# A change to a kernel

A Trainium2 kernel in Tile. Each change is traced through the code before it is run; then its result is given, and at the end why.

## The inputs

From the reference program:

~~~python
D_MODEL = 1024
BATCH = 1
SEQ = 256
DEPTH = 1
N_HEADS = 8
HEAD_DIM = D_MODEL // N_HEADS
ATTN_WIDTH = N_HEADS * HEAD_DIM
CONV_WIDTH = D_MODEL
CONV_KERNEL = 31
MOBA_BLOCK = 256
MOBA_TOPK = 3
Q_CHUNK = 64
D_FF = -(-8 * D_MODEL // (3 * 256)) * 256
EPS = 1e-6
IN_SPLITS = (CONV_WIDTH, CONV_WIDTH, ATTN_WIDTH, ATTN_WIDTH, ATTN_WIDTH, D_MODEL, D_MODEL)
IN_WIDTH = sum(IN_SPLITS)
kernel_name = 'hybrid_conformer_conv_moba_swiglu'
_first_inputs = setup_inputs
_narrow_inputs = setup_inputs
_drawn_inputs = setup_inputs
def setup_inputs(seed: int = 0) -> dict:
    key = jax.random.key(seed)
    ks = jax.random.split(key, 20)
    f32 = jnp.float32
    def nrm(k, shape, fan_in):
        return jax.random.normal(k, shape, f32) * (fan_in ** -0.5)
    def gain(k, shape):
        return 1.0 + 0.01 * jax.random.normal(k, shape, f32)
    def bias(k, shape):
        return 0.01 * jax.random.normal(k, shape, f32)
    return {
        'x': jax.random.normal(ks[0], (BATCH, SEQ, D_MODEL), f32),
        'norm1_g': gain(ks[1], (DEPTH, D_MODEL)),
        'w_in': nrm(ks[2], (DEPTH, D_MODEL, IN_WIDTH), D_MODEL),
        'dw_w': nrm(ks[3], (DEPTH, CONV_KERNEL, CONV_WIDTH), CONV_KERNEL),
        'dw_b': bias(ks[4], (DEPTH, CONV_WIDTH)),
        'conv_ln_g': gain(ks[5], (DEPTH, CONV_WIDTH)),
        'conv_ln_b': bias(ks[6], (DEPTH, CONV_WIDTH)),
        'w_conv_out': nrm(ks[7], (DEPTH, CONV_WIDTH, D_MODEL), CONV_WIDTH),
        'q_norm_g': gain(ks[8], (DEPTH, HEAD_DIM)),
        'k_norm_g': gain(ks[9], (DEPTH, HEAD_DIM)),
        'w_attn_out': nrm(ks[10], (DEPTH, ATTN_WIDTH, D_MODEL), ATTN_WIDTH),
        'w_out': nrm(ks[11], (DEPTH, D_MODEL, D_MODEL), D_MODEL),
        'norm2_g': gain(ks[12], (DEPTH, D_MODEL)),
        'w_ffn_gate': nrm(ks[13], (DEPTH, D_MODEL, D_FF), D_MODEL),
        'w_ffn_up': nrm(ks[14], (DEPTH, D_MODEL, D_FF), D_MODEL),
        'w_ffn_down': nrm(ks[15], (DEPTH, D_FF, D_MODEL), D_FF),
    }
def setup_inputs(seed=0):
    import zlib
    import numpy as np
    out = dict(_first_inputs(seed))
    spreads = {}
    factors = {'norm1_g': 8.0,
     'dw_b': 7.615,
     'conv_ln_g': 8.0,
     'conv_ln_b': 8.0,
     'q_norm_g': 8.0,
     'k_norm_g': 8.0,
     'norm2_g': 8.0}
    for name, (base, spread) in spreads.items():
        noise = np.random.default_rng([zlib.crc32(name.encode()), seed]).standard_normal(out[name].shape)
        drawn = base * np.exp(spread * noise) if base else spread * noise
        out[name] = __import__('jax').numpy.asarray(drawn.astype(out[name].dtype))
    for name, factor in factors.items():
        out[name] = (out[name] * factor).astype(out[name].dtype)
    return out
def setup_inputs(seed=0):
    out = dict(_narrow_inputs(seed))
    wider = {'dw_b': 4.81, 'conv_ln_g': 7.59, 'conv_ln_b': 7.52, 'norm2_g': 4.64}
    for name, times in wider.items():
        mean = out[name].mean()
        out[name] = (mean + times * (out[name] - mean)).astype(out[name].dtype)
    return out
def setup_inputs(seed=0):
    import zlib
    import numpy as np
    out = dict(_drawn_inputs(seed))
    spreads = {}
    factors = {}
    for name, (base, spread) in spreads.items():
        noise = np.random.default_rng([zlib.crc32(name.encode()), seed]).standard_normal(out[name].shape)
        drawn = base * np.exp(spread * noise) if base else spread * noise
        out[name] = __import__('jax').numpy.asarray(drawn.astype(out[name].dtype))
    for name, factor in factors.items():
        out[name] = (out[name] * factor).astype(out[name].dtype)
    return out
~~~

## The kernel

This version passes the check below.

~~~python
from collections import defaultdict
from contextlib import ExitStack
import concourse.bass as bass
import concourse.tile as tile
from concourse import mybir
from concourse.masks import make_identity
from concourse._compat import with_exitstack
F32 = mybir.dt.float32
F32R = mybir.dt.float32r
BF16 = mybir.dt.bfloat16
AF = mybir.ActivationFunctionType
ALU = mybir.AluOpType
PSUM = bass.MemoryType.PSUM
P = 128
D = 1024
S = 256
T = S // P
H = 8
KC = 31
FF = 2816
KD = D // P
KF = FF // P
CW = 512
G = 2
EPS = 1e-6
BIG = 1e30
N_DW = KD * KC
C_DB, C_LG, C_LB, C_G2 = (KD * i for i in range(4))
C_QG = 4 * KD
C_KG = C_QG + 1
C_DW = C_KG + 1
N_PAR = C_DW + N_DW
RAW_BUFS = 5
POOL_FROM, POOL_TO = 12, 60
POOL_EVERY = 2
SPL_BUFS = 8
AHEAD = 6
HEAD_STEP = (0, 3, 6, 9)
SLOT = 2.6
LOW_PART = 1.14
TAP = 0.4
TAP_ALONE = 0.53
LAG = 1.0
REFILL = 2
LEAD = 12
WARM = 10
XG = 16
TABLE_SLOT = 57
class Chunk:
    def __init__(self, name, w, lhs, nk, done):
        self.name, self.w, self.lhs, self.nk, self.done = name, w, lhs, nk, done
        self.acc = None
@with_exitstack
def hybrid_block(ctx: ExitStack, tc: tile.TileContext, x, xT, par, w_in, w_co, w_ao, w_o, w_gu, w_dn, out):
    nc = tc.nc
    cst = ctx.enter_context(tc.tile_pool(name="cst", bufs=1))
    wp = ctx.enter_context(tc.tile_pool(name="wp", bufs=1))
    t8 = ctx.enter_context(tc.tile_pool(name="t8", bufs=2))
    sm = ctx.enter_context(tc.tile_pool(name="sm", bufs=2))
    ps = ctx.enter_context(tc.tile_pool(name="ps", bufs=1, space=PSUM))
    early = ctx.enter_context(ExitStack())
    ea = early.enter_context(tc.tile_pool(name="ea", bufs=1))
    ctx.enter_context(tc.manual_schedule())
    def bank(name, *shape):
        return ps.tile([P, *shape], F32, tag="tr", bufs=2, name=name)
    slots = []
    pre, jobs, post, late = (defaultdict(list) for _ in range(4))
    busy = defaultdict(int)
    pe_side, dve_side = defaultdict(float), defaultdict(float)
    def add(*chunks):
        n = chunks[0].nk // G
        parts = [range(n)] if len(chunks) == 1 else [range(n // 2), range(n // 2, n)]
        for part in parts:
            for c in chunks:
                slots.extend((c, g) for g in part)
    raw, hi, lo = {}, {}, {}
    at = {"dma": 0, "split": 0}
    def parts(i):
        return [slice(j, j + 1) for j in range(G)] if i < 3 else [slice(0, G)]
    def stream_dma(upto):
        while at["dma"] < min(upto, len(slots)):
            i = at["dma"]
            c, g = slots[i]
            raw[i] = wp.tile([P, G, CW], F32, tag="raw", bufs=RAW_BUFS, name=f"raw{i}")
            for part in parts(i):
                if i == 0:
                    load_x(part.start, part.stop)
                (nc.sync if i or part.start else nc.scalar).dma_start(raw[i][:, part, :], c.w[g][:, part, :])
                between(i, part)
            at["dma"] += 1
    def on_pool(i):
        return POOL_FROM <= i < POOL_TO and i % POOL_EVERY == POOL_EVERY - 1
    def stream_split(upto):
        while at["split"] < min(upto, len(slots)):
            i = at["split"]
            hi[i] = wp.tile([P, G, CW], F32R, tag="whi", bufs=SPL_BUFS, name=f"whi{i}")
            lo[i] = wp.tile([P, G, CW], F32R, tag="wlo", bufs=SPL_BUFS, name=f"wlo{i}")
            r = raw.pop(i)
            eng = nc.gpsimd if on_pool(i) else nc.vector
            for part in parts(i):
                if i == 0:
                    split_x(part.start)
                nc.scalar.copy(hi[i][:, part, :], r[:, part, :])
                eng.tensor_sub(lo[i][:, part, :], r[:, part, :], hi[i][:, part, :].bitcast(F32))
            at["split"] += 1
    def pair(name):
        return (
            t8.tile([P, KD, S], F32R, tag="t8h", name=name + "h"),
            t8.tile([P, KD, S], F32R, tag="t8l", name=name + "l"),
        )
    def mm3(c, i, g, t, acc=None, cols=slice(0, CW), first=0, last=None):
        xh, xl = c.lhs()
        acc = c.acc[t] if acc is None else acc
        last = c.nk - 1 if last is None else last
        tok = slice(t * P, (t + 1) * P)
        for j in range(G):
            k = g * G + j
            nc.tensor.matmul(acc, xh[:, k, tok], hi[i][:, j, cols], start=(k == first), stop=False)
            nc.tensor.matmul(acc, xl[:, k, tok], hi[i][:, j, cols], start=False, stop=False)
            nc.tensor.matmul(acc, xh[:, k, tok], lo[i][:, j, cols], start=False, stop=(k == last))
    prm = cst.tile([P, N_PAR], F32, name="prm")
    xt = ea.tile([P, XG + KD * S], F32, tag="vs", name="xt")
    xs = cst.tile([P, T, D], F32, name="xs")
    warm = cst.tile([P, P], BF16, name="warm")
    nc.vector.memset(warm, 0.0)
    tiny = cst.tile([P, 1], F32, name="tiny")
    def load_table(func):
        nc.scalar.activation(tiny, warm[:, :1], func)
    wps = bank("wps", 4, P)
    for _ in range(WARM):
        nc.tensor.matmul(wps, warm, warm[:, None, :].to_broadcast([P, 4, P]), start=True, stop=True)
    ident = cst.tile([P, P], F32, name="ident")
    make_identity(nc, ident)
    ones = cst.tile([P, 1], F32, name="ones")
    nc.gpsimd.memset(ones, 1.0)
    mhalf = cst.tile([P, 8], F32, name="mhalf")
    nc.gpsimd.memset(mhalf, -0.5)
    mone = cst.tile([P, T], F32, name="mone")
    nc.gpsimd.memset(mone, -1.0)
    dist = cst.tile([P, 3, P], F32, name="dist")
    for b, base in ((0, 0), (1, -P), (2, 0)):
        nc.gpsimd.iota(dist[:, b, :], pattern=[[1, P]], base=base, channel_multiplier=-1,
                       allow_small_or_imprecise_dtypes=True)
    for b in (0, 2):
        nc.gpsimd.affine_select(out=dist[:, b, :], in_=dist[:, b, :], compare_op=ALU.is_ge, fill=-BIG,
                                base=0, pattern=[[-1, P]], channel_multiplier=1)
    def rsqrt_mean(o, ss, n, width):
        nc.gpsimd.tensor_scalar(o, ss, 1.0 / n, EPS, op0=ALU.mult, op1=ALU.add)
        nc.gpsimd.tensor_tensor(o, o, mhalf[:, :width], op=ALU.pow)
    xg, aoT, yT, mT, hT = {}, {}, {}, {}, {}
    rstd = cst.tile([P, T], F32, name="rstd")
    rhalf = cst.tile([P, T], F32, name="rhalf")
    rstd2 = cst.tile([P, T], F32, name="rstd2")
    gqs = cst.tile([P, 1], F32, name="gqs")
    def r1(t):
        return rstd[:, t : t + 1]
    cacc, ca = {}, {}
    yt = {}
    bst = sm.tile([P, T, 4, 6], F32, bufs=1, name="bst")
    mv = sm.tile([P, T, 2], F32, bufs=1, name="mv")
    lr = sm.tile([P, T], F32, bufs=1, name="lr")
    chains = [{"j": None, "k": 0, "next": b} for b in range(2)]
    load = {"pe": 0.0, "dve": 0.0, "turn": 0}
    def clear(ch):
        j = ch["next"]
        cv = ch["cv"] = ps.tile([P, KC - 1 + S], F32, tag=f"cv{j % 2}", bufs=1, name=f"cv{j}")
        nc.vector.memset(cv[:, : KC - 1], 0.0)
    def refill(ch):
        j, cv = ch["next"], ch["cv"]
        for t in range(T):
            nc.tensor.transpose(cv[:, KC - 1 + t * P : KC - 1 + (t + 1) * P],
                                ca[j // 2][:, t, (j % 2) * P : (j % 2 + 1) * P], ident)
        cacc[j] = ea.tile([P, S], F32, tag="cacc", bufs=4, name=f"cacc{j}")
        ch["j"], ch["k"], ch["next"] = j, 0, j + 2
    def conv_tap(ch):
        j, k = ch["j"], ch["k"]
        w = prm[:, C_DW + j * KC + k : C_DW + j * KC + k + 1]
        src = ch["cv"][:, k : k + S]
        if k == 0:
            nc.vector.tensor_scalar(cacc[j], src, w, prm[:, C_DB + j : C_DB + j + 1], op0=ALU.mult, op1=ALU.add)
        else:
            nc.vector.scalar_tensor_tensor(cacc[j], src, w, cacc[j], op0=ALU.mult, op1=ALU.add)
        ch["k"] += 1
    def run_taps(slot, until):
        while load["dve"] + TAP <= until:
            live = [ch for ch in chains if ch["j"] is not None]
            if not live:
                return
            load["turn"] += 1
            ch = live[load["turn"] % len(live)]
            if len(live) > 1 and load["turn"] % 3 == 0:
                a, b = chains
                lead = (a["j"] - b["j"] + 1) // 2 * KC + a["k"] - b["k"]
                aim = 0 if a["j"] == KD - 2 else LEAD
                ch = a if lead < aim else b if lead > aim else ch
            conv_tap(ch)
            load["dve"] += TAP if len(live) > 1 else TAP_ALONE
            if ch["k"] == KC:
                j, ch["j"] = ch["j"], None
                want_refill(slot, ch)
                if j % 2:
                    last = j == KD - 1
                    at_ = slot + 3
                    if not last and not busy[slot + REFILL]:
                        at_ = slot + REFILL
                    while not last and busy[at_] > 1:
                        at_ += 1
                    (post if at_ == slot + REFILL else jobs)[at_].append(lambda p=j // 2: norm_stats(p))
                    busy[at_] += at_ != slot + REFILL
                    pe_side[at_] += 0.45
                    dve_side[at_] += 0.7
                    if last:
                        for i in range(4):
                            jobs[at_ + 2 + i // 2].append(lambda i=i: norm_back(2 * i))
    def want_refill(slot, ch):
        j = ch["next"]
        if j < KD and j // 2 in ca:
            clear(ch)
            slot += REFILL
            (jobs if busy[slot] else post)[slot].append(lambda: refill(ch))
            pe_side[slot] += 0.25
            dve_side[slot] += 0.1
    def conv_done(p):
        def done(slot, acc):
            first = slot + (2 if p == 0 else 1)
            def gate():
                a = ea.tile([P, T, 256], F32, tag="ca", bufs=4, name=f"ca{p}")
                for t in range(T):
                    sg = sm.tile([P, 256], F32, tag="e0", name=f"csg{p}{t}")
                    nc.scalar.activation(sg, acc[t][:, :256], AF.Sigmoid, scale=r1(t))
                    nc.vector.scalar_tensor_tensor(a[:, t, :], acc[t][:, 256:], r1(t), sg, op0=ALU.mult, op1=ALU.mult)
                ca[p] = a
                for ch in chains:
                    if ch["j"] is None and ch["next"] // 2 == p:
                        clear(ch)
                        (jobs[first + 2] if p == 0 else post[first]).append(lambda ch=ch: refill(ch))
            pre[first].append(gate)
            dve_side[first] += 0.8
        return done
    def norm_stats(p):
        if not yt:
            yt[0] = ea.tile([P, T, D], F32, tag="yt", name="yt")
        tr = bank(f"ytr{p}", T, 256)
        for t in range(T):
            for j in range(2):
                nc.tensor.transpose(tr[:, t, j * P : (j + 1) * P], cacc[2 * p + j][:, t * P : (t + 1) * P], ident)
        nc.scalar.copy(yt[0][:, :, p * 256 : (p + 1) * 256], tr)
        for t in range(T):
            nc.vector.bn_stats(bst[:, t, p, :], tr[:, t, :])
        if p == KD // 2 - 1:
            norm_scale()
    def norm_scale():
        for t in range(T):
            nc.vector.bn_aggr(mv[:, t, :], bst[:, t])
        rsqrt_mean(lr, mv[:, :, 1], 1, T)
        for t in range(T):
            nc.vector.tensor_scalar(yt[0][:, t, :], yt[0][:, t, :], mv[:, t, 0:1], lr[:, t : t + 1],
                                    op0=ALU.subtract, op1=ALU.mult)
    def norm_back(k2):
        if not yT:
            yT[0] = pair("y")
        yh, yl = yT[0]
        tr = bank(f"yb{k2}", 2, S)
        sl = sm.tile([P, 2, S], F32, tag="u", name=f"sl{k2}")
        for j in range(2):
            for t in range(T):
                nc.tensor.transpose(tr[:, j, t * P : (t + 1) * P],
                                    yt[0][:, t, (k2 + j) * P : (k2 + j + 1) * P], ident)
        for j in range(2):
            k = k2 + j
            nc.scalar.activation(sl[:, j, :], tr[:, j, :], AF.Silu, bias=prm[:, C_LB + k : C_LB + k + 1],
                                 scale=prm[:, C_LG + k : C_LG + k + 1])
        nc.scalar.copy(yh[:, k2 : k2 + 2, :], sl)
        nc.vector.tensor_sub(yl[:, k2 : k2 + 2, :], sl, yh[:, k2 : k2 + 2, :].bitcast(F32))
    vs = {}
    qk = {}
    def normed(name, b):
        def done(slot, acc):
            st = {}
            def squares(t):
                if t == 0:
                    st["sq"] = sm.tile([P, T, 4], F32, tag="sq", name="sq")
                sq = st["sq"]
                for h in range(4):
                    junk = sm.tile([P, P], F32, tag="junk", name="junk")
                    nc.scalar.activation(junk, acc[t][:, h * P : (h + 1) * P], AF.Square, scale=r1(t),
                                         accum_out=sq[:, t, h : h + 1])
            def root():
                m = st["m"] = sm.tile([P, T, 4], F32, tag="m", name="m")
                rsqrt_mean(m.rearrange("p t h -> p (t h)"), st["sq"].rearrange("p t h -> p (t h)"), P, 8)
                for t in range(T):
                    nc.gpsimd.tensor_scalar_mul(m[:, t, :], m[:, t, :], r1(t))
            def scale(t):
                if t == 0:
                    qk[name, b] = ea.tile([P, T, CW], F32, tag=name, name=f"{name}{b}")
                o = qk[name, b]
                eng = nc.gpsimd if name == "k" else nc.vector
                heads = lambda a: a.rearrange("p (h e) -> p h e", e=P)
                nc.vector.tensor_tensor(heads(o[:, t, :]), heads(acc[t]), st["m"][:, t, :, None].to_broadcast([P, 4, P]),
                                  op=ALU.mult)
            late[slot + 1].append(lambda: squares(0))
            late[slot + 2].append(lambda: squares(1))
            late[slot + 2].append(root)
            late[slot + 3].append(lambda: scale(0))
            pre[slot + 4].append(lambda: scale(1))
        return done
    def v_done(b):
        def done(slot, acc):
            def evac(t):
                if not vs:
                    vs[0] = ea.tile([P, T, D], F32, tag="vs", name="vs")
                nc.scalar.activation(vs[0][:, t, b * CW : (b + 1) * CW], acc[t], AF.Copy, scale=r1(t))
            late[slot + 1].append(lambda: evac(0))
            late[slot + 2].append(lambda: evac(1))
            at_ = [slot + 2 + i for i in HEAD_STEP]
            for i in range(4):
                head(at_[i - 1] if i else slot + 1, at_[i], at_[i + 1] + 4 if i < 3 else at_[i] + 5, 4 * b + i)
        return done
    def head(first, slot, end, h):
        hs = slice((h % 4) * P, (h % 4 + 1) * P)
        vh = slice(h * P, (h + 1) * P)
        halves = ((0, slice(0, 1)), (1, slice(1, 3)))
        s = {}
        def turn():
            tq = bank(f"tq{h}", 4, P)
            for i, n in enumerate("qk"):
                for t in range(T):
                    nc.tensor.transpose(tq[:, 2 * i + t, :], qk[n, h // 4][:, t, hs], ident)
            s["q"] = sm.tile([P, S], F32, tag="qT", bufs=4, name=f"qT{h}")
            s["k"] = sm.tile([P, S], F32, tag="kT", bufs=4, name=f"kT{h}")
            nc.scalar.activation(s["q"], tq[:, 0:2, :], AF.Copy, scale=gqs)
            nc.scalar.activation(s["k"], tq[:, 2:4, :], AF.Copy, scale=prm[:, C_KG : C_KG + 1])
        def score():
            s["bias"] = sm.tile([P, 3, P], F32, tag="bias", name=f"bias{h}")
            nc.gpsimd.tensor_scalar_mul(s["bias"], dist, 2.0 ** (-8.0 * (h + 1) / H))
            s["sc"] = bank(f"sc{h}", 4, P)
            nc.tensor.matmul(s["sc"][:, 1:3, :], s["q"][:, P:], s["k"], start=True, stop=True)
            nc.tensor.matmul(s["sc"][:, 0, :], s["q"][:, :P], s["k"][:, :P], start=True, stop=True)
            most()
        def most():
            s["nmx"] = sm.tile([P, T], F32, tag="nmx", name=f"nmx{h}")
            for t, b in halves:
                nc.vector.tensor_tensor_reduce(s["bias"][:, b, :], s["sc"][:, b, :], s["bias"][:, b, :], scale=-1.0,
                                               scalar=3.0e38, op0=ALU.add, op1=ALU.min,
                                               accum_out=s["nmx"][:, t : t + 1])
        def expo():
            p = s["p"] = sm.tile([P, 3, P], F32, tag="p", name=f"p{h}")
            den = s["den"] = sm.tile([P, T], F32, tag="den", name=f"den{h}")
            for t, b in halves:
                nc.scalar.activation(p[:, b, :], s["bias"][:, b, :], AF.Exp, bias=s["nmx"][:, t : t + 1], scale=-1.0,
                                     accum_out=den[:, t : t + 1])
            nc.gpsimd.tensor_tensor(den, den, mone, op=ALU.pow)
        def divide():
            for t, b in halves:
                nc.scalar.activation(s["p"][:, b, :], s["p"][:, b, :], AF.Copy, scale=s["den"][:, t : t + 1])
        def turn_p():
            tp = bank(f"tp{h}", 4, P)
            for i in range(3):
                nc.tensor.transpose(tp[:, i, :], s["p"][:, i, :], ident)
            s["pT"] = sm.tile([P, 3, P], F32, tag="pT", name=f"pT{h}")
            nc.scalar.copy(s["pT"], tp[:, 0:3, :])
        def values():
            if not aoT:
                aoT[0] = pair("ao")
            pv = bank(f"pv{h}", S)
            nc.tensor.matmul(pv, vs[0][:, 0, vh], s["pT"][:, 0:2, :], start=True, stop=False)
            nc.tensor.matmul(pv[:, P:], vs[0][:, 1, vh], s["pT"][:, 2, :], start=False, stop=True)
            nc.scalar.copy(aoT[0][0][:, h, :], pv)
            nc.vector.tensor_sub(aoT[0][1][:, h, :], pv, aoT[0][0][:, h, :].bitcast(F32))
        for i in (first, slot, slot + 4, end):
            busy[i] += 1
        pe_side[first] += 0.45
        pe_side[slot] += 0.65
        pe_side[slot + 4] += 0.35
        pe_side[end] += 0.65
        dve_side[slot] += 0.7
        dve_side[end] += 0.35
        jobs[slot].insert(0, score)
        jobs[first].append(turn)
        pre[slot + 2].append(expo)
        pre[slot + 3].append(divide)
        jobs[slot + 4].append(turn_p)
        jobs[end].append(values)
    sgs = ea.tile([P, 2, T, D], F32, tag="sgs", name="sgs")
    mg = sgs[:, 1]
    def gate_done(i, b):
        def done(slot, acc):
            def evac():
                for t in range(T):
                    nc.scalar.activation(sgs[:, i, t, b * CW : (b + 1) * CW], acc[t], AF.Tanh,
                                         scale=rhalf[:, t : t + 1])
            pre[slot + 1].append(evac)
        return done
    def attn_done(b):
        cols = slice(b * CW, (b + 1) * CW)
        def done(slot, acc):
            def evac():
                for t in range(T):
                    nc.vector.scalar_tensor_tensor(mg[:, t, cols], mg[:, t, cols], 1.0, acc[t],
                                                   op0=ALU.add, op1=ALU.mult)
            late[slot + 1].append(evac)
        return done
    def merge_done(b):
        cols = slice(b * CW, (b + 1) * CW)
        def done(slot, acc):
            def evac():
                for t in range(T):
                    u = sm.tile([P, CW], F32, tag="u", name=f"u{b}{t}")
                    nc.vector.scalar_tensor_tensor(u, sgs[:, 0, t, cols], 1.0, acc[t], op0=ALU.add, op1=ALU.mult)
                    nc.vector.tensor_add(mg[:, t, cols], mg[:, t, cols], u)
            def turn():
                if not mT:
                    mT[0] = pair("m")
                mh, ml = mT[0]
                for k2 in (4 * b, 4 * b + 2):
                    tr = bank(f"mtr{k2}", 2, S)
                    for j in range(2):
                        for t in range(T):
                            nc.tensor.transpose(tr[:, j, t * P : (t + 1) * P],
                                                mg[:, t, (k2 + j) * P : (k2 + j + 1) * P], ident)
                    nc.scalar.activation(mh[:, k2 : k2 + 2, :], tr, AF.Copy, scale=0.5)
                    nc.vector.scalar_tensor_tensor(ml[:, k2 : k2 + 2, :], tr, 0.5, mh[:, k2 : k2 + 2, :].bitcast(F32),
                                                   op0=ALU.mult, op1=ALU.subtract)
            pre[slot + 1].append(evac)
            jobs[slot + 2].append(turn)
        return done
    s2 = sm.tile([P, 128], F32, bufs=1, name="s2")[:, : 2 * T].rearrange("p (t b) -> p t b", b=2)
    def out_done(b):
        cols = slice(b * CW, (b + 1) * CW)
        def done(slot, acc):
            def evac():
                for t in range(T):
                    nc.vector.tensor_add(xs[:, t, cols], xs[:, t, cols], acc[t])
            def turn():
                if not hT:
                    hT[0] = pair("h")
                hh, hl = hT[0]
                for k2 in (4 * b, 4 * b + 2):
                    tr = bank(f"htr{k2}", 2, S)
                    for j in range(2):
                        for t in range(T):
                            nc.tensor.transpose(tr[:, j, t * P : (t + 1) * P],
                                                xs[:, t, (k2 + j) * P : (k2 + j + 1) * P], ident)
                    for j in range(2):
                        k = k2 + j
                        g = prm[:, C_G2 + k : C_G2 + k + 1]
                        nc.scalar.activation(hh[:, k, :], tr[:, j, :], AF.Copy, scale=g)
                        nc.vector.scalar_tensor_tensor(hl[:, k, :], tr[:, j, :], g, hh[:, k, :].bitcast(F32),
                                                       op0=ALU.mult, op1=ALU.subtract)
            def squares():
                for t in range(T):
                    junk = sm.tile([P, CW], F32, tag="u", name="junk2")
                    nc.scalar.activation(junk, xs[:, t, cols], AF.Square, accum_out=s2[:, t, b : b + 1])
                if b:
                    nc.vector.tensor_add(rstd2, s2[:, :, 0], s2[:, :, 1])
                    rsqrt_mean(rstd2, rstd2, D, T)
            pre[slot + 1].append(evac)
            jobs[slot + 2].append(turn)
            late[slot + 2].append(squares)
        return done
    ff = {}
    def ffn_done(c):
        def done(slot, acc):
            f = {}
            def gate():
                for t in range(T):
                    r = rstd2[:, t : t + 1]
                    sg = sm.tile([P, 256], F32, tag="e0", name=f"fs{c}{t}")
                    nc.scalar.activation(sg, acc[t][:, :256], AF.Silu, scale=r)
                    f[t] = sm.tile([P, 256], F32, tag="e1", name=f"f{c}{t}")
                    nc.vector.scalar_tensor_tensor(f[t], acc[t][:, 256:], r, sg, op0=ALU.mult, op1=ALU.mult)
            def turn():
                if not ff:
                    early.close()
                    late_pool = ctx.enter_context(tc.tile_pool(name="ff", bufs=1))
                    ff[0] = (late_pool.tile([P, KF, S], F32R, name="fh"), late_pool.tile([P, KF, S], F32R, name="fl"))
                fh, fl = ff[0]
                k2 = slice(2 * c, 2 * c + 2)
                tr = bank(f"ftr{c}", 2, S)
                for j in range(2):
                    for t in range(T):
                        nc.tensor.transpose(tr[:, j, t * P : (t + 1) * P], f[t][:, j * P : (j + 1) * P], ident)
                nc.scalar.copy(fh[:, k2, :], tr)
                nc.vector.tensor_sub(fl[:, k2, :], tr, fh[:, k2, :].bitcast(F32))
            pre[slot + 1].append(gate)
            jobs[slot + 2].append(turn)
        return done
    def store(b, t, acc, cols=slice(0, CW)):
        to = slice(b * CW + cols.start, b * CW + cols.stop)
        o = sm.tile([P, cols.stop - cols.start], F32, tag="u", name=f"o{b}{t}{cols.start}")
        nc.vector.tensor_add(o, acc, xs[:, t, to])
        nc.sync.dma_start(out[t * P : (t + 1) * P, to], o)
    def down_done(b):
        def done(slot, acc):
            if b == 0:
                late[slot + 1].append(lambda: [store(b, t, acc[t]) for t in range(T)])
        return done
    for p in range(KD // 2):
        add(Chunk(f"conv{p}", w_in[p], lambda: xg[0], KD, conv_done(p)))
    for b in range(2):
        add(Chunk(f"q{b}", w_in[4 + b], lambda: xg[0], KD, normed("q", b)))
        add(Chunk(f"k{b}", w_in[6 + b], lambda: xg[0], KD, normed("k", b)))
        add(Chunk(f"v{b}", w_in[8 + b], lambda: xg[0], KD, v_done(b)))
    for i in range(2):
        for b in range(2):
            add(Chunk(f"g{i}{b}", w_in[10 + 2 * i + b], lambda: xg[0], KD, gate_done(i, b)))
    for b in range(2):
        add(Chunk(f"ao{b}", w_ao[b], lambda: aoT[0], KD, attn_done(b)))
    add(*(Chunk(f"co{b}", w_co[b], lambda: yT[0], KD, merge_done(b)) for b in range(2)))
    add(*(Chunk(f"wo{b}", w_o[b], lambda: mT[0], KD, out_done(b)) for b in range(2)))
    ffn = [Chunk(f"gu{c}", w_gu[c], lambda: hT[0], KD, ffn_done(c)) for c in range(FF // 256)]
    add(*ffn[:2])
    for c in ffn[2:]:
        add(c)
    for b in range(2):
        add(Chunk(f"dn{b}", w_dn[b], lambda: ff[0], KF, down_done(b)))
    xg[0] = pair("xg")
    def xk(k0, k1):
        return xt[:, XG + k0 * S : XG + k1 * S].rearrange("p (k s) -> p k s", s=S)
    def load_x(k0, k1):
        cols = slice(XG + k0 * S if k0 else 0, XG + k1 * S)
        nc.sync.dma_start(xt[:, cols], xT[:, cols])
    def between(i, part):
        if i == 0:
            if part.stop == G:
                load_x(2, 4)
        elif i < KD // 2 - 1 and part.stop == G:
            load_x(2 * i + 2, 2 * i + 4)
    def split_x(k):
        g, one = xt[:, k : k + 1], slice(k, k + 1)
        nc.scalar.activation(xg[0][0][:, one, :], xk(k, k + 1), AF.Copy, scale=g)
        nc.vector.scalar_tensor_tensor(xg[0][1][:, one, :], xk(k, k + 1), g, xg[0][0][:, one, :].bitcast(F32),
                                       op0=ALU.mult, op1=ALU.subtract)
    stream_dma(AHEAD)
    load_table(AF.Sigmoid)
    sq = ea.tile([P, 2, S], F32, tag="yt", name="sq0")
    def square(q):
        if q == 0:
            nc.scalar.activation(sq, xk(0, 2), AF.Square)
            return
        s = sm.tile([P, 2, S], F32, tag="u", name=f"xsq{q}")
        nc.scalar.activation(s, xk(2 * q, 2 * q + 2), AF.Square)
        nc.gpsimd.tensor_add(sq, sq, s)
        if q == KD // 2 - 1:
            nc.gpsimd.tensor_add(sq[:, 0, :], sq[:, 0, :], sq[:, 1, :])
    for i in range(6):
        stream_split(i + 1)
        for k in (2 * i + 2, 2 * i + 3):
            if k < KD:
                split_x(k)
        if i >= 2:
            square(i - 2)
    def first_norm():
        ss = bank("ss", T)
        for t in range(T):
            nc.tensor.matmul(ss[:, t : t + 1], sq[:, 0, t * P : (t + 1) * P], ones, start=True, stop=True)
        nc.vector.tensor_scalar(rstd, ss, 1.0 / D, EPS, op0=ALU.mult, op1=ALU.add)
        nc.gpsimd.tensor_tensor(rstd, rstd, mhalf[:, :T], op=ALU.pow)
        nc.gpsimd.tensor_scalar_mul(rhalf, rstd, 0.5)
        nc.gpsimd.tensor_scalar_mul(gqs, prm[:, C_QG : C_QG + 1], float(P) ** -0.5)
    post[4].append(first_norm)
    late[0].append(lambda: nc.scalar.dma_start(prm, par))
    late[16].append(lambda: nc.scalar.dma_start(xs, x.rearrange("(t p) d -> p t d", p=P)))
    late[TABLE_SLOT].append(lambda: load_table(AF.Silu))
    n = len(slots)
    tail = 3
    split_k = KF - tail * G
    for slot, (c, g) in enumerate(slots):
        for job in pre.pop(slot, ()):
            job()
        if g == 0:
            c.acc = [ps.tile([P, CW], F32, tag="mm", bufs=4, name=f"{c.name}_{t}") for t in range(T)]
        if slot < n - tail:
            mm3(c, slot, g, 0)
        stream_dma(slot + AHEAD + RAW_BUFS)
        stream_split(slot + AHEAD)
        for job in jobs.pop(slot, ()):
            job()
        if slot < n - tail:
            mm3(c, slot, g, 1, last=split_k - 1 if c is slots[-1][0] else None)
            if slot == n - tail - 1:
                nc.vector.tensor_add(xs[:, 1, D - CW :], xs[:, 1, D - CW :], c.acc[1])
            for job in post.pop(slot, ()):
                job()
        elif slot == n - 1:
            for i in range(tail):
                mm3(c, n - tail + i, g - tail + 1 + i, 0)
            store(1, 0, c.acc[0])
            for part in range(2):
                cols = slice(part * CW // 2, (part + 1) * CW // 2)
                end = bank(f"end{part}", CW // 2)
                for i in range(tail):
                    mm3(c, n - tail + i, g - tail + 1 + i, 1, end, cols, first=split_k)
                store(1, 1, end, cols)
        load["pe"] += SLOT + pe_side.get(slot, 0.0)
        load["dve"] = max(load["dve"], load["pe"] - SLOT) + (0.0 if on_pool(slot + AHEAD) else LOW_PART) + dve_side.get(slot, 0.0)
        for job in late.pop(slot, ()):
            job()
        run_taps(slot, load["pe"] + LAG)
        if g == c.nk // G - 1:
            c.done(slot, c.acc)
    assert not (pre or jobs or post or late)
def kernel(**inputs):
    import numpy as np
    import concourse.bacc as bacc
    from concourse.bass_utils import run_bass_kernel_spmd
    def cols(w):
        k, n = w.shape
        return w.reshape(k // (G * P), G, P, n // CW, CW).transpose(3, 0, 2, 1, 4)
    def vec(v):
        return v.reshape(-1, P).T
    i = {name: np.asarray(a) for name, a in inputs.items()}
    x = i["x"].reshape(S, D)
    gate, up = i["w_ffn_gate"][0], i["w_ffn_up"][0]
    gu = np.stack([gate.reshape(D, FF // 256, 256), up.reshape(D, FF // 256, 256)], axis=2).reshape(D, 2 * FF)
    dw = i["dw_w"][0].reshape(KC, KD, P).transpose(2, 1, 0).reshape(P, N_DW)
    par = np.concatenate([vec(i[n][0]) for n in (
        "dw_b", "conv_ln_g", "conv_ln_b", "norm2_g", "q_norm_g", "k_norm_g")] + [dw], axis=1)
    w_in = i["w_in"][0]
    cu, cg = (w_in[:, j * D : (j + 1) * D].reshape(D, KD // 2, 256) for j in range(2))
    conv = np.stack([cg, cu], axis=2).reshape(D, 2 * D)
    w_in = np.concatenate([conv, w_in[:, 2 * D :]], axis=1)
    arrays = {
        "x": x,
        "xT": np.concatenate([vec(i["norm1_g"]), np.zeros((P, XG - KD), np.float32),
                              x.T.reshape(KD, P, S).transpose(1, 0, 2).reshape(P, KD * S)], axis=1),
        "par": par,
        "w_in": cols(w_in),
        "w_co": cols(i["w_conv_out"][0]),
        "w_ao": cols(i["w_attn_out"][0]),
        "w_o": cols(i["w_out"][0]),
        "w_gu": cols(gu),
        "w_dn": cols(i["w_ffn_down"][0]),
    }
    nc = bacc.Bacc("TRN2", target_bir_lowering=False, num_devices=1)
    feed, args = {}, []
    for name, a in arrays.items():
        a = np.ascontiguousarray(a)
        feed[f"in_{name}"] = a
        args.append(nc.dram_tensor(f"in_{name}", a.shape, mybir.dt.from_np(a.dtype), kind="ExternalInput").ap())
    o = nc.dram_tensor("out_0", (S, D), F32, kind="ExternalOutput").ap()
    with tile.TileContext(nc) as tc:
        hybrid_block(tc, *args, o)
    r = run_bass_kernel_spmd(nc, [feed], core_ids=[0])
    return r.results[0]["out_0"].reshape(1, S, D)
~~~

## The check

Each version is built for the chip and then run in the instruction-level simulator with its race detector on. The run must end, and the outputs must be finite and agree with the reference within bounds. A version can fail by a data race, a semaphore race, a deadlock, NaN or inf, wrong values, a read of memory that it has not written, or a refusal by the build. The simulator fills memory that was never written with NaN and refuses most reads of bytes that still belong to an earlier tile. Tile gives a tile its slot at its first write; tiles of one tag take their slots in the order in which the code first writes them, while other ready work may be reordered; a deadlock over slots is found when the kernel is built.

## Change 1, to the kernel above

~~~diff
--- before.py
+++ after.py
@@ -35,7 +35,7 @@
 POOL_EVERY = 2
 SPL_BUFS = 8
 AHEAD = 6
-HEAD_STEP = (0, 3, 6, 9)
+HEAD_STEP = ((0, 4, 8, 12), (3, 6, 9, 12))
 SLOT = 2.6
 LOW_PART = 1.14
 TAP = 0.4
@@ -294,10 +294,9 @@
                 if t == 0:
                     qk[name, b] = ea.tile([P, T, CW], F32, tag=name, name=f"{name}{b}")
                 o = qk[name, b]
-                eng = nc.gpsimd if name == "k" else nc.vector
-                heads = lambda a: a.rearrange("p (h e) -> p h e", e=P)
-                nc.vector.tensor_tensor(heads(o[:, t, :]), heads(acc[t]), st["m"][:, t, :, None].to_broadcast([P, 4, P]),
-                                  op=ALU.mult)
+                for h in range(4):
+                    nc.scalar.activation(o[:, t, h * P : (h + 1) * P], acc[t][:, h * P : (h + 1) * P], AF.Copy,
+                                         scale=st["m"][:, t, h : h + 1])
             late[slot + 1].append(lambda: squares(0))
             late[slot + 2].append(lambda: squares(1))
             late[slot + 2].append(root)
@@ -312,9 +311,9 @@
                 nc.scalar.activation(vs[0][:, t, b * CW : (b + 1) * CW], acc[t], AF.Copy, scale=r1(t))
             late[slot + 1].append(lambda: evac(0))
             late[slot + 2].append(lambda: evac(1))
-            at_ = [slot + 2 + i for i in HEAD_STEP]
+            at_ = [slot + 2 + i for i in HEAD_STEP[b]]
             for i in range(4):
-                head(at_[i - 1] if i else slot + 1, at_[i], at_[i + 1] + 4 if i < 3 else at_[i] + 5, 4 * b + i)
+                head(at_[i - 1] if i else at_[0] - 1, at_[i], at_[i + 1] + 4 if i < 3 else at_[i] + 5, 4 * b + i)
         return done
     def head(first, slot, end, h):
         hs = slice((h % 4) * P, (h % 4 + 1) * P)
@@ -504,8 +503,7 @@
     for i in range(2):
         for b in range(2):
             add(Chunk(f"g{i}{b}", w_in[10 + 2 * i + b], lambda: xg[0], KD, gate_done(i, b)))
-    for b in range(2):
-        add(Chunk(f"ao{b}", w_ao[b], lambda: aoT[0], KD, attn_done(b)))
+    add(*(Chunk(f"ao{b}", w_ao[b], lambda: aoT[0], KD, attn_done(b)) for b in range(2)))
     add(*(Chunk(f"co{b}", w_co[b], lambda: yT[0], KD, merge_done(b)) for b in range(2)))
     add(*(Chunk(f"wo{b}", w_o[b], lambda: mT[0], KD, out_done(b)) for b in range(2)))
     ffn = [Chunk(f"gu{c}", w_gu[c], lambda: hT[0], KD, ffn_done(c)) for c in range(FF // 256)]
~~~

### Trace

**Step 1. The diff, hunk by hunk.**
- `HEAD_STEP` becomes two tuples. It moves when most heads' `turn`, `score`, `expo`, `divide`, `turn_p` and `values` are emitted, so it touches tags `tr`, `qT`, `kT`, `bias`, `nmx`, `p`, `den`, `pT`, and the reads of `qk` tiles (tags `q`, `k`, pool `ea`, bufs=1).
- `scale(t)` moves from one `nc.vector.tensor_tensor` to four `nc.scalar.activation` calls per token tile. It reads the `mm` PSUM accumulator and `st["m"]`.
- `v_done` indexes `HEAD_STEP[b]`. The first head's `turn` goes to `at_[0] - 1`.
- The two `ao` chunks are added together, so their slots interleave.

**Step 2. Slot table.** Each KD chunk has 8 // 2 = 4 slots. The conv chunks take 0-15, q0 16-19, k0 20-23, v0 24-27, q1 28-31, k1 32-35, v1 36-39, the g chunks 40-55, ao 56-63, co 64-71 and wo 72-79.

**Step 3. New head slots.** v0 finishes at 27, so `at_` = [29, 33, 37, 41].
- Turns fall at 28, 29, 33, 37.
- `turn_p` falls at 33, 37, 41, 45.
- `values` falls at 37, 41, 45, 46.

v1 finishes at 39, so `at_` = [44, 47, 50, 53].
- Turns fall at 43, 44, 47, 50.
- `values` falls at 51, 54, 57, 58.

Before the change, heads 0-3 had `at_` = [29, 32, 35, 38], with turns at 28, 29, 32, 35.

**Step 4. Are heads 6 and 7 ready for `ao`?** `values` for them is emitted at 57 and 58. The interleaved order is ao0 g0,1 at 56-57, ao1 g0,1 at 58-59, ao0 g2,3 at 60-61, ao1 g2,3 at 62-63. Columns k=6,7 are first read by g=3 at slot 61. At slots 56-59 only k=0..3 is read, and those `values` end by 46. `add`, with `parts = [range(n // 2), range(n // 2, n)]`, closes this.

**Step 5. Accumulators for the pair.** Two `ao` chunks hold four `mm` tiles, which is all of bufs=4. ao1 at slot 58 needs g11's tiles, whose `evac` is in `pre[56]`. co0 at 64 needs ao0's, read in `late[62]`; co1 at 66 needs ao1's, read in `late[64]`. All of these reads are emitted before the writes that need the space.

**Step 6. Is the new ScalarE operand legal?** `scale=st["m"][:, t, h : h + 1]` is a [128,1] SBUF operand. The input is PSUM fp32 and the output is SBUF fp32. The Trainium skill's ScalarE page gives ACTIVATE a per-partition pointer scale, and the PSUM page lets ScalarE read PSUM. `m` is written by `root` in `late[slot+2]`, before `scale(0)` in `late[slot+3]`. The result is acc × m per head, the same product as before.

**Step 7. Does q1 get its slot in time?** Tag `q` has one buffer. `qk["q", 1]` is created and first written in `scale(0)` of q1, done at 31, hence `late[34]`. The q0 tile is read by
`nc.tensor.transpose(tq[:, 2 * i + t, :], qk[n, h // 4][:, t, hs], ident)`
for heads 0-3. The last such read is head 3's turn, now in `jobs[37]`. So the ScalarE write emitted at the end of slot 34 must wait for TensorE transposes emitted in slot 37.

Previously the last read was in `jobs[35]`. The write at `late[34]` also waited on a later-emitted transpose then, but TensorE had only slot 35's matmuls for k1 in front of that transpose. Those use k1's accumulators, taken at slot 32, and `hi`/`lo` tiles split at slot 29. That wait could end.

**Step 8. What stands before slot 37's transposes now?** On TensorE, slot 36 begins v1:
`c.acc = [ps.tile([P, CW], F32, tag="mm", bufs=4, name=f"{c.name}_{t}") for t in range(T)]`.
The order of `mm` tiles is v0_0, v0_1 (slot 24), q1_0, q1_1 (28), k1_0, k1_1 (32), v1_0, v1_1 (36). With four buffers, v1_0 takes the bank of q1_0. q1_0 is last read by q1's `scale(0)`, and q1_1 by `scale(1)` in `pre[35]`.

The chain is therefore as follows.
- `mm3` of v1 at slot 36 waits for q1's `scale(0)` and `scale(1)` to release the `mm` banks.
- `scale(0)` waits for the q0 tile to be released by head 3's turn.
- That turn stands on TensorE in slot 37, behind slot 36's `mm3`.

This closes a cycle.

**Step 9. Could the order on TensorE break the cycle?** The code enters `tc.manual_schedule()`, whose body is not printed. If it keeps each engine in code order, nothing passes slot 36's matmul and the cycle is permanent. If ready work could overtake, the turn of head 3 would need a `tr` bank after those of score 2, `values` 0 and `turn_p` 1 in `jobs[37]`.

`turn_p` 1 needs `expo` and `divide` from `pre[35]` and `pre[36]`, which are ScalarE work emitted after `scale(0)`. ScalarE is itself held at `scale(0)`, so that engine would have to be reordered too. In code order there is thus a second cycle: scale(0) → turn 3 → `tr` bank order → `turn_p` 1 → `divide` behind scale(0). The move to ScalarE made this one; on VectorE the `divide` would not have been behind it.

**Step 10. The k tile.** k1's `scale(0)` is in `late[38]`, after the last k0 read in `jobs[37]`. That side is open; only `q` is caught.

**Step 11. The second half and small tags.** Head 4's turn is at 43, after q1 and k1 are scaled at 35 and 39. `pT` has two buffers, and in slot 37 `values` 0 is appended before `turn_p` 1, so reads precede reuse. The `bias` and `p` tags are reused at least three slots apart. `expo` of head 7 is in `pre[55]`, ahead of the Silu table load at `late[57]`. The `assert not (pre or jobs or post or late)` holds, since every new slot is below the end.

**Step 12. Weighing.** Operands, values and the `ao` interleave hold. The single-buffered `q` tile does not: its last reader moved from slot 35 to slot 37, past slot 36 where TensorE needs the banks that the blocked scaling still holds. The forecast is a deadlock over slots, found when the kernel is built. The remaining doubt is whether the manual schedule lets engines overtake.

Verdict before the run: it deadlocks (chance of passing: 14 in 100).

### Result

The version deadlocked.

~~~text
DeadlockException: Deadlock detected!
Tile q1_1201 (needed by I-1202, InstActivation from kernel.py::298) is waiting for a slot of tag 'q' of pool 'ea' (bufs=1); all of that tag's slots are held by q0_779.
Tile raw45_1226 (needed by I-1227, InstDMACopy from kernel.py::88) is waiting for a slot of tag 'raw' of pool 'wp' (bufs=5); all of that tag's slots are held by raw40_1040, raw41_1066, raw42_1097, raw43_1128, raw44_1189.
Tile v1_0_1245 (needed by I-1247, InstMatmult from kernel.py::118) is waiting for a slot of tag 'mm' of pool 'ps' (bufs=4); all of that tag's slots are held by k1_0_1089, k1_1_1090, q1_0_953, q1_1_954.
If the tiles on a line above must be live at the same time, raise bufs= for their tag or give some of them another tag.
  line 640, in kernel: with tile.TileContext(nc) as tc:
~~~

## Trying a fix

Steps 7 and 8 found this. `q1_1201` at line 298 is q1's `scale(0)`, kept out of `q0_779` until head 3's turn in slot 37; `v1_0_1245` needs q1's bank in slot 36, and the raw45 line is likely queued behind the blocked `scale(0)`. The turn can be moved ahead of slot 34's `late`.

~~~diff
--- before.py
+++ after.py
@@ -313,6 +313,7 @@
             late[slot + 2].append(lambda: evac(1))
             at_ = [slot + 2 + i for i in HEAD_STEP[b]]
+            turns = (at_[0] - 1, at_[0], at_[1], at_[2] if b else slot + 7)
             for i in range(4):
-                head(at_[i - 1] if i else at_[0] - 1, at_[i], at_[i + 1] + 4 if i < 3 else at_[i] + 5, 4 * b + i)
+                head(turns[i], at_[i], at_[i + 1] + 4 if i < 3 else at_[i] + 5, 4 * b + i)
         return done
     def head(first, slot, end, h):
~~~

Head 3's turn moves to `jobs[34]`, so every q0 read is emitted before q1's `scale(0)` in `late[34]`, and k0 is free long before 38. Tags `qT` and `kT` have four buffers, enough for heads 0 to 3. The new `busy` and `pe_side` entries shift convolution jobs slightly. A hidden risk is `norm_back`: its `yh` takes xg's slot, so it must come after slot 55. A pass looks likely. Chance of passing: 82 in 100.

The patched version passed the check.

The pass confirms the cause: with head 3's turn in `jobs[34]`, q1's `scale(0)` no longer meets a reader emitted after it. This cures the fault for the check and adds no wait; the patched version was not run on a chip. All hunks of the change stay. Only head 3's turn leaves the new spacing, so its `qT` and `kT` tiles are held longer. The feared `norm_back` fault did not appear. The printed code shows no other place to mend.

## Why change 1 failed

The deciding rule has two halves. The first write of a tile waits until the last use of an earlier tile frees a slot of the tag; the message shows q1's tile waiting for the one that q0's holds. Engines here keep the emitted order: `tc.manual_schedule()` is entered without its body being printed, and the deadlock agrees with that reading. What protected these lines was the original slot 35 for head 3's turn: after the blocked write, yet before slot 36.

On a chip. The build stops while the instructions are being ordered, so no program exists and nothing reaches a chip.

The trace in hindsight. Step 8 decided it, on top of steps 3 and 7.

Step 7 is false where it says "TensorE had only slot 35's matmuls for k1 in front of that transpose". `jobs[slot].insert(0, score)` also put head 2's score matmuls there, since its slot was 35. It is also false that slot 35's `hi`/`lo` tiles were split at slot 29: `stream_split(slot + AHEAD)` stops below index 35 in slot 29, so they were split in slot 30. Neither error changes the verdict.

Steps 8 and 9 rested on the unprinted `tc.manual_schedule()` keeping engine order; the deadlock shows that nothing overtook to break the cycle.

Step 9's second cycle, through `turn_p` 1 and `divide`, follows from the code but is not named by the message. The patched version lacks it, because head 3's turn in slot 34 precedes both `turn_p` 1 and the `scale(0)` that held ScalarE.

To carry over. When a change delays the last reader of a tile whose buffer a later tile takes, find where that later tile is first written. Then check whether anything ahead of the reader on its own engine waits for that first write, directly or through work that stands behind the write.
